# A change to a kernel

A Trainium2 kernel in Tile. Each change is traced through the code before it is run; then its result is given, and at the end why.

## The inputs

From the reference program:

~~~python
D_MODEL = 1024
BATCH = 1
SEQ = 2048
DEPTH = 1
DEC_BATCH = 1
DEC_SEQ = 64
PAST_LEN = 4096
CHUNK = 64
Q_BLOCK = 128
H_A = 4
DK_A = 64
DV_A = 2 * DK_A
W_A = H_A * DV_A
H_B = 4
DK_B = 128
DV_B = 128
W_B = H_B * DV_B
QK_A = H_A * 2 * DK_A
QK_B = H_B * DK_B
W_IN = 2 * QK_A + 2 * W_A + 2 * QK_B + 2 * W_B + 2 * D_MODEL
EPS = 1e-6
kernel_name = "hybrid_diffattn_retention_stream_step"
_drawn_inputs = setup_inputs
def setup_inputs(seed: int = 0) -> dict:
    key = jax.random.key(seed)
    ks = jax.random.split(key, 20)
    f32 = jnp.float32
    nrm = lambda k, shape: jax.random.normal(k, shape, f32)
    return {
        "x_prompt": nrm(ks[0], (BATCH, SEQ, D_MODEL)),
        "x_sample": nrm(ks[1], (DEC_BATCH, DEC_SEQ, D_MODEL)),
        "cache_k_diff": nrm(ks[2], (DEPTH, DEC_BATCH, PAST_LEN, H_A, 2, DK_A)),
        "cache_v_diff": nrm(ks[3], (DEPTH, DEC_BATCH, PAST_LEN, H_A, DV_A)),
        "state_ret": nrm(ks[4], (DEPTH, DEC_BATCH, H_B, DK_B, DV_B)),
        "norm_g": 1.0 + 0.02 * nrm(ks[5], (DEPTH, D_MODEL)),
        "w_in": nrm(ks[6], (DEPTH, D_MODEL, W_IN)) * D_MODEL ** -0.5,
        "b_gate": 0.01 * nrm(ks[7], (DEPTH, 2, D_MODEL)),
        "qn_g": 1.0 + 0.02 * nrm(ks[8], (DEPTH, DK_A)),
        "kn_g": 1.0 + 0.02 * nrm(ks[9], (DEPTH, DK_A)),
        "lam_q1": 0.1 * nrm(ks[10], (DEPTH, DK_A)),
        "lam_k1": 0.1 * nrm(ks[11], (DEPTH, DK_A)),
        "lam_q2": 0.1 * nrm(ks[12], (DEPTH, DK_A)),
        "lam_k2": 0.1 * nrm(ks[13], (DEPTH, DK_A)),
        "subln_g": 1.0 + 0.02 * nrm(ks[14], (DEPTH, DV_A)),
        "w_o_diff": nrm(ks[15], (DEPTH, W_A, D_MODEL)) * W_A ** -0.5,
        "w_o_ret": nrm(ks[16], (DEPTH, W_B, D_MODEL)) * W_B ** -0.5,
        "w_out": nrm(ks[17], (DEPTH, D_MODEL, D_MODEL)) * D_MODEL ** -0.5,
    }
def setup_inputs(seed=0):
    import zlib
    import numpy as np
    out = dict(_drawn_inputs(seed))
    spreads = {}
    factors = {'b_gate': 8.0, 'qn_g': 8.0, 'lam_q1': 8.0, 'lam_q2': 3.18, 'subln_g': 8.0}
    for name, (base, spread) in spreads.items():
        noise = np.random.default_rng([zlib.crc32(name.encode()), seed]).standard_normal(out[name].shape)
        drawn = base * np.exp(spread * noise) if base else spread * noise
        out[name] = __import__('jax').numpy.asarray(drawn.astype(out[name].dtype))
    for name, factor in factors.items():
        out[name] = (out[name] * factor).astype(out[name].dtype)
    return out
~~~

## The kernel

This version passes the check below. Parts that the changes do not touch are left out, as marked.

~~~python
from contextlib import ExitStack
import numpy as np
import concourse.bass as bass
import concourse.tile as tile
from concourse import mybir
F32 = mybir.dt.float32
F32R = mybir.dt.float32r
F16 = mybir.dt.float16
AF = mybir.ActivationFunctionType
ALU = mybir.AluOpType
AX = mybir.AxisListType
PSUM = bass.MemoryType.PSUM
T = 2048
NS = 64
TT = T + NS
D = 1024
KC = 8
PAST = 4096
EPS = 1e-6
SLOPES = [2.0 ** -2, 2.0 ** -4, 2.0 ** -6, 2.0 ** -8]
GAMMA = [1.0 - 2.0 ** (-5.0 - h) for h in range(4)]
KB_SCALE = 128.0 ** -0.5
GW = 264
FARW = 1920
NEAR0 = 384
ROWS = 10
BUFS = {"thi": 1, "tlo": 2, "ev": 3, "q": 2, "K": 4, "V": 4, "ath": 2, "atl": 2,
        "ws": 3, "w": 16, "r_o": 1, "r_sq": 1, "r_hi": 1, "r_lo": 1, "state": 1,
        "mm": 2, "s": 2, "at": 2, "pv": 1, "tp": 1,
        "oz": 7, "og": 8, "ga": 3, "gb": 3, "wst": 4, "mo": 4, "xr": 8, "cap": 6}
LAT = 250.0
SLACK = 400.0
PACE = 700.0
LATE = 1000.0
LAND = 2000.0
DMA_LAT = 2600.0
# ... lines 37 to 44 stand in the diff
HALVES = [[(a, 0, 0), (b, 0, 1), (b, 1, 0), (a, 1, 1)] for a, b in ((0, 1), (1, 0))]
class Res:
    def __init__(self, n):
        self.free = [0.0] * n
class Task:
    def __init__(self, gen, prio, seq):
        self.gen, self.prio, self.seq, self.wake = gen, prio, seq, 0.0
class Hybrid:
    def __init__(self, tc, ins, outs):
        self.tc = tc
        self.nc = tc.nc
        self.i = ins
        self.o = outs
        self.pe = self.act = self.dve = self.pool = self.dma = 0.0
        self.tasks = []
        self.seq = 0
        self.res = {k: Res(n) for k, n in BUFS.items()}
        self.res["row"] = Res(ROWS)
        self.live = {"z": 0, "w": 0, "r": 0}
        self.done = set()
    def spawn(self, gen, prio, zone=None):
        if zone:
            gen = self.counted(gen, zone)
            self.live[zone] += 1
        self.seq += 1
        self.tasks.append(Task(gen, prio, self.seq))
# ... lines 71 to 73 left out
    def loop(self):
        while self.tasks:
# ... lines 76 to 81 left out
            if best is None:
                self.pe = min(t.wake for t in self.tasks if not callable(t.wake))
                continue
# ... lines 85 to 98 left out
    def has(self, *tags):
        return all(self.res[t].free for t in tags)
# ... lines 101 to 108 left out
    def V(self, n, ready=0.0, rate=1.05):
        self.dve = max(self.dve, ready) + rate * n + 155
        return self.dve + LAT
# ... lines 112 to 118 left out
    def st(self, dst, src, nbytes=0):
# ... lines 120 to 143 left out
    def consts(self):
# ... lines 145 to 194 left out
        for _ in range(9):
# ... lines 196 to 198 left out
    def rsqrt_small(self, ms, n, ready):
# ... lines 200 to 211 left out
        for _ in range(3):
            self.tr = self.V(70, self.act)
        return y
    def xtiles(self, half):
        i = self.i
        t = [(i["x_prompt"][0, 1024 * half + 128 * j:1024 * half + 128 * j + 128, :], 128,
              j // 4, (j % 4) * 128) for j in range(8)]
        if half == 0:
            t.append((i["x_sample"][0], 64, 1, 512))
        return t
    def x_alloc(self, seg):
        xp = self.xp
        n = (512, 576)[seg]
        self.xh[seg] = xp.tile([128, KC, n], F32R, tag=f"xh{seg}", name=f"xh{seg}")
        self.xl[seg] = xp.tile([128, KC, n], F32R, tag=f"xl{seg}", name=f"xl{seg}")
    def x_prep(self):
        self.xq = []
        self.xin = []
        self.xfly = 0
        gn = tg = None
        yield from self.take("row")
        jk = self.row("xjk")
# ... lines 234 to 240 stand in the diff
            self.xq.append(None)
            tx = self.ld(xt, src, 4096 * r)
            if j == 0:
                yield from self.take("row")
                gz = self.row("gz")
                self.nc.vector.memset(gz[:, :512], 0.0)
                self.nc.gpsimd.memset(gz[:, 512:], 0.0)
                tg = self.ld(gz[0:1, :], self.i["norm_g"][0:1, :], 4096)
                self.ld(self.ident, self.i["c_ident"], 1 << 16)
                gn = [self.psum("s") for _ in range(2)]
                self.gz = (gz, tg)
            self.xin.append([xt, jk, gn, tx, tg, r, seg, col, left])
            yield self.pe
        yield lambda: left[0] == 0
        self.give("s", self.dve + LAT, 2)
        self.give("row", self.dve + LAT)
    def x_roots(self):
        nc = self.nc
        yield from self.take("row")
        self.dg = self.row("dg")
        for j in range(8):
            yield lambda: self.rooting < 2
# ... lines 263 to 268 left out
    def x_root(self, j, xt, t):
        nc = self.nc
        yield t
        st = self.sp.tile([128, 3], F32, tag="x_st", name="x_st")
# ... lines 273 to 291 left out
        self.rooted.append(t)
    def x_scaled(self):
        nc = self.nc
        for p in range(4):
            yield from self.take("row", 2)
            xT = [self.row("xT") for _ in range(2)]
# ... lines 298 to 323 left out
            self.xscaled.append((xT, t))
# ... lines 325 to 334 left out
                self.seg_free[seg] = None
                self.x_alloc(seg)
            yield t
            for k in range(2):
                for c in range(0, 4, 2):
                    ks = slice(4 * k + c, 4 * k + c + 2)
                    hi = self.xh[seg][:, ks, col:col + 256]
                    lo = self.xl[seg][:, ks, col:col + 256]
                    xk = xT[k][:, 256 * c:256 * c + 512].rearrange("p (c t) -> p c t", c=2)
                    nc.scalar.copy(hi, xk)
                    t2 = self.A(512, self.pe)
                    nc.vector.tensor_sub(lo, xk, hi.bitcast(F32))
                    t2 = self.V(612, t2)
                self.give("row", t2)
                yield self.act - PACE
            self.xt_ready += [t2, t2]
    def spread(self):
        gz, t = self.gz
        self.until(t)
        for k, ps in enumerate(self.xin[0][2]):
            yield from self.take("s")
# ... lines 356 to 362 stand in the diff
    def warm(self, n):
        ps = self.psum("at")
        for _ in range(n):
            self.nc.tensor.matmul(ps[:, 0:128], self.ones, self.ones, start=True, stop=True)
            self.P(512)
    def norm_sums(self, j):
        nc = self.nc
        xt, jk, gn, t, tg, r, seg, col, left = self.xin[j]
        st = self.sp.tile([128, 3], F32, tag="x_st", name="x_st")
        ss, ms, y = (st[:r, k:k + 1] for k in range(3))
        nc.scalar.activation(jk[:r], xt, AF.Square, accum_out=ss)
        self.xin[j] += [ss, ms, y, self.A(1024, max(self.pe, t), 190)]
    def norm_log(self, j):
        nc = self.nc
        ss, ms, y, t = self.xin[j][9:]
        nc.scalar.activation(y, ss, AF.Ln, scale=1.0 / D, bias=self.epst[:y.shape[0]])
        nc.scalar.activation(y, y, AF.Exp, scale=-0.5)
        self.A(1, 0, 100)
        self.xin[j].append(self.A(1, 0, 40))
    def norm_mean(self, j):
        ss, ms, y, t = self.xin[j][9:13]
        self.nc.vector.tensor_scalar(ms, ss, 1.0 / D, EPS, op0=ALU.mult, op1=ALU.add)
        self.V(100, t)
    def norm_root(self, j):
        nc = self.nc
        ss, ms, y, t, t2 = self.xin[j][9:]
        nc.vector.tensor_scalar(ms, y, y, ms, op0=ALU.mult, op1=ALU.mult)
        nc.vector.tensor_scalar(ms, ms, -0.5, 1.5, op0=ALU.mult, op1=ALU.add)
        nc.vector.tensor_scalar(y, y, ms, 128.0, op0=ALU.mult, op1=ALU.mult)
        for _ in range(3):
            self.V(60, t2)
    def norm_scale(self, j):
        xt, jk, gn, tx, tg, r, seg, col, left, ss, ms, y, t, t2 = self.xin[j]
        for k, g in enumerate(gn):
            sl = slice(512 * k, 512 * k + 512)
            self.nc.vector.scalar_tensor_tensor(out=xt[:, sl], in0=xt[:, sl], scalar=y, in1=g[:r],
# ... lines 399 to 405 stand in the diff
        for q in range(2):
            tag = "tp" if q == 0 else "pv"
            yield from self.take(tag)
            tp = self.psum(tag)
            for c in range(4):
                nc.tensor.transpose(tp[:, c * r:(c + 1) * r],
                                    xt[:, (4 * q + c) * 128:(4 * q + c + 1) * 128],
                                    self.ident[:r, :r])
                t = self.P(256)
            pv = tp[:, :4 * r].rearrange("p (c t) -> p c t", c=4)
            hi = self.xh[seg][:, 4 * q:4 * q + 4, col:col + r]
            lo = self.xl[seg][:, 4 * q:4 * q + 4, col:col + r]
            nc.scalar.copy(hi, pv)
            nc.vector.tensor_sub(lo, pv, hi.bitcast(F32))
            t2 = self.V(4 * r, self.A(4 * r, t))
            self.give(tag, t2)
            if r == 64:
# ... lines 423 to 430 stand in the diff
    def w_load(self):
        for half in range(2):
# ... lines 433 to 438 stand in the diff
                    pool = {"ws": self.wp, "ev": self.ep}.get(tag, self.ap)
                    if wide:
                        st = self.sb(pool, [128, 512], tag, "ws")
                        src = self.i["w_in"][0, 128 * q:128 * q + 128, c0:c0 + 512]
                    else:
                        st = self.sb(pool, [128, 2, 256], tag)
                        src = self.i["w_in"][0, 256 * q:256 * q + 256, c0:c0 + 256] \
                            .rearrange("(c p) n -> p c n", p=128)
                    t = self.ld(st, src, 1 << 18)
                    self.wst.append((st, t, tag))
                    self.wloads += 1
                    yield self.pe
# ... lines 451 to 457 stand in the diff
        u = q % 2 if shape[1:] == [2, 512] else 0
        if u == 0:
            for tag in tags:
                yield from self.take(tag)
            self.wroom = [self.sb(pool, shape, tag, n, F32R) for tag, n in zip(tags, ("wh", "wl"))]
        if not wide:
            return self.wroom, tags
        return [w[:, u] for w in self.wroom], tags if u == shape[1] - 1 else ()
    def w_split(self):
        yield lambda: self.opened
        while self.pieces:
            low = yield from self.w_piece(True)
            yield from low
    def w_piece(self, wait):
        wide, nw, q = self.pieces.pop(0)
        n = self.npiece = self.npiece + 1
        yield lambda: len(self.wst) > 0
        st, t, tag = self.wst.pop(0)
        (h, l), tags = yield from self.w_room(wide, nw, q)
        if wait and t > self.pe:
            yield t
        self.nc.scalar.copy(h, st)
        th = self.A(512, max(self.pe, t))
        return self.w_low(wide, n, st, h, l, th, tag, tags)
    def w_low(self, wide, n, st, h, l, t, tag, tags):
        th = t
        if n in (5, 7, 8):
            self.nc.vector.tensor_sub(l, st, h.bitcast(F32))
            t = self.V(512, t)
        else:
            self.nc.gpsimd.tensor_sub(l, st, h.bitcast(F32))
            t = self.G(512, t)
        self.give(tag, t)
        if wide:
            self.wq.append((h, l, t, tags, th))
        else:
            self.wq.append((h[:, 0], l[:, 0], t, (), th))
            self.wq.append((h[:, 1], l[:, 1], t, tags, th))
        yield self.pe
    def w_unit(self, us, c):
        if len(us) <= c:
            yield lambda: len(self.wq) > 0
            us.append(self.wq.pop(0))
        u = us[c]
        if u[2] > self.pe:
            yield u[2]
        return u
    def mm_group(self, ps, n, us, wsl, x, wfirst, last, between=None):
        nc = self.nc
        seg, xsl = x
        if ps.shape[0] == 64:
            both = self.both
        for c in range(KC):
            a, b, _, tags, _ = yield from self.w_unit(us, c)
# ... lines 512 to 526 left out
            if c == KC - 1 and ps.shape[0] == 64:
                self.xs_left -= 1
                if self.xs_left == 0:
                    self.give("row", self.pe + LAT)
            if c % 2 and c < KC - 1:
                yield self.pe
                if between:
                    yield from between(c)
    def opening(self, fin):
        nc = self.nc
        tiles = self.xtiles(0)
        self.seg_free = [None, None]
        self.x_alloc(0)
        self.x_alloc(1)
        yield from self.take("row")
        self.xs = self.sb(self.ap, [128, KC, 128], "row", "xs", F32R)
        self.xs_left = 4
        us, low = [], []
        yield lambda: len(self.xin) > 0
        self.norm_sums(0)
        self.norm_log(0)
        self.norm_mean(0)
# ... lines 549 to 564 stand in the diff
        yield from self.take("mm")
# ... lines 566 to 571 stand in the diff
                self.norm_log(2)
                self.norm_mean(2)
                self.norm_root(2)
                continue
            if not us:
                assert len(self.wq) == KC
                us += [self.wq.pop(0) for _ in range(len(self.wq))]
            h, l, t, _, th = us[c]
            x, w = (xl if k == "X" else xh)[:, c, :128], l if k == "L" else h
            self.until(t if k == "L" else th)
            nc.tensor.matmul(ps, x, w, start=(k, c) == ("H", 0), stop=(k, c) == ("L", KC - 1))
            self.P(512)
            if k == "L":
                yield self.pe
        self.spawn(fin(ps, 128, 1, 0, self.pe + LAT), 0, "w")
        self.norm_scale(2)
        self.opened = True
        for j in range(1, 9):
            def between(c):
                if c == 1 and j + 2 < 9:
                    yield lambda: len(self.xin) > j + 2
                    self.norm_sums(j + 2)
                    self.norm_log(j + 2)
                if c == 3 and j + 1 < 9:
                    if j + 2 < 9:
                        self.norm_mean(j + 2)
                        self.norm_root(j + 2)
                    yield from self.x_tile(j + 1)
                    if j + 2 < 9:
                        self.norm_scale(j + 2)
            src, r, seg, col = tiles[j]
            yield from self.take("mm")
            ps = self.both = self.psum("mm")
            self.until(self.xt_ready[j])
            yield from self.mm_group(ps[:r], 512, us, slice(0, 512), (seg, slice(col, col + r)), False,
                                     j == 8, between)
# ... lines 608 to 614 stand in the diff
        tiles = self.xtiles(half)
        per, n = (1, 512) if wide else (2, 256)
        for j0 in range(0, len(tiles), per):
            group = tiles[j0:j0 + per]
            yield from self.take("mm")
            ps = self.psum("mm")
            for u, (src, r, seg, col) in enumerate(group):
                if fresh:
                    yield lambda: len(self.xt_ready) > j0 + u
                    yield self.xt_ready[j0 + u]
                self.both = ps[:, :n]
                yield from self.mm_group(ps[:r, n * u:n * u + n], n, us, slice(0, n),
                                         (seg, slice(col, col + r)), False, j0 + u == len(tiles) - 1)
                if u < len(group) - 1:
                    yield self.pe
            t0 = 1024 * half + 128 * j0 if j0 < 8 else T
            self.spawn_fin(fin, ps, r, n * len(group), len(group), t0)
            yield self.pe
    def spawn_fin(self, fin, ps, r, n, nu, t0):
        t = self.pe + LAT
        done = fin(ps[:r, :n], r, nu, t0, t) if r == 128 else self.halves(ps[:, :n], n, t, fin, t0)
        self.spawn(done, 0, "w")
    def halves(self, ps, n, t, fin, t0):
        yield from self.take("ev")
        up = self.sb(self.ep, [128, 512], "ev", "up")[:, :n]
        self.nc.scalar.copy(up, ps)
        t = self.A(n, t)
        self.give("mm", t)
        yield t
        yield from self.take("tlo")
        dn = self.sb(self.ep, [128, 512], "tlo", "dn")[0:64, :n]
        t = self.ld(dn, up[64:128], 256 * n)
        yield t + 2000
        self.nc.vector.tensor_add(up[0:64], up[0:64], dn)
        t = self.V(n, t)
        self.give("tlo", t)
        yield from fin(up[0:64], 64, 1, t0, t, "ev")
    def rows_out(self, dst, src, nu, nbytes):
        if nu == 1:
            return self.st(dst, src, nbytes)
        return self.st(dst.rearrange("(u p) n -> p u n", u=nu), src.rearrange("p (u n) -> p u n", u=nu),
                       nu * nbytes)
    def fin_qk(self, which, g, nh=2):
        nc = self.nc
        ep = self.ep
        hs = slice(2 * g, 2 * g + nh)
        def fin(ps, r, nu, t0, t, bank="mm"):
# ... lines 662 to 737 left out
        def fin(ps, r, nu, t0, t, bank="mm"):
# ... lines 739 to 770 left out
        def fin(ps, r, nu, t0, t, bank="mm"):
# ... lines 772 to 780 left out
    def transposed(self, half, dst, d0, scale=None, grouped=True, final=False):
# ... lines 782 to 876 left out
    def load_head(self, half, h):
        ap = self.ap
        nu = half + 1
        ks = [[None] * nu for _ in range(2)]
        vs = [[None] * nu for _ in range(2)]
# ... lines 882 to 887 left out
                for j in range(2):
                    o = 64 * (j ^ c)
                    tk = self.ld(k[o:o + 64].bitcast(F32), self.kT[j][h, 64 * c:64 * c + 64, usl], 1 << 18)
                ks[c][u] = k
        for u in range(nu):
            usl = slice(1024 * u, 1024 * u + 1024)
            for j in range(2):
                yield from self.take("V")
                v = self.sb(ap, [128, 8, 128], "V", dt=F32R)
                tv = self.ld(v.bitcast(F32), self.vN[j][usl, 128 * h:128 * h + 128]
                             .rearrange("(t p) e -> p t e", p=128), 1 << 19)
                vs[j][u] = v
        self.heads.append((ks, vs, tk, tv))
    def load_q(self, h, p):
        t0 = 256 * p
        yield from self.take("q")
        q = self.sb(self.ap, [128, 4, 256], "q", dt=F32R)
        for j in range(2):
            qj = self.qT[j][h, :, t0:t0 + 256].rearrange("(c d) t -> d c t", c=2)
            for o in (0, 64):
                t = self.ld(q[o:o + 64, 2 * j:2 * j + 2].bitcast(F32), qj, 1 << 17)
# ... lines 909 to 924 stand in the diff
        if n <= 4:
            return [(0, nk)]
        if n > 8:
            m = [(0, 512), (512, 512)]
            return m + [(1024 + a, b) for a, b in self.chunks(nk - 1024)]
        last = 4 if n != 5 else 3
        return [(0, nk - 128 * last), (nk - 128 * last, 128 * last)]
    def attn_head(self, half, h):
        yield lambda: len(self.heads) > 0
        ks, vs, tk, tv = self.heads.pop(0)
        yield tk
        for p in range(4 * half, 4 * half + 4):
            yield lambda: len(self.qs) > 0
            q, tq = self.qs.pop(0)
            yield tq
            pair = {"n": 0, "rows": [None, None], "t": 0.0}
            for b in range(2):
                yield from self.qk_block(h, p, b, ks, q, pair)
            self.give("q", self.pe + LAT)
            self.spawn(self.at_pv(h, p, vs, tv, pair, p % 4 == 3), 1, "z")
        self.give("K", self.pe + LAT, 2 * (half + 1))
    def qk_block(self, h, p, b, ks, q, pair):
# ... lines 947 to 952 left out
        st = []
        for c in range(2):
            yield from self.take("row", nu)
            units = [self.row() for _ in range(nu)]
# ... lines 957 to 986 left out
            st.append((units, mx, t))
        self.spawn(self.softmax(st, nk, b, pair), 1, "z")
        yield self.pe
    def softmax(self, st, nk, b, pair):
# ... lines 991 to 994 left out
        for units, mx, t in st:
            us = [u[:, :min(1024, nk - 1024 * k)] for k, u in enumerate(units)]
            rows.append(us)
# ... lines 998 to 1004 left out
            ls.append(lp)
# ... lines 1006 to 1030 left out
    def at_pv(self, h, p, vs, tv, pair, last_pair):
# ... lines 1032 to 1039 left out
        done = [0.0]
        def mms(segs, ah, al, t2):
            if t2 > self.pe:
                yield t2
            for kt, s0, n in segs:
# ... lines 1045 to 1049 left out
                for _ in range(3):
                    done[0] = self.P(256)
            self.give("ath", done[0])
            self.give("atl", done[0])
            yield self.pe
        todo = None
        for kp in range(nkt // 2):
# ... lines 1057 to 1061 left out
            for kt in (2 * kp, 2 * kp + 1):
                s0 = w
                for b in range(2):
                    if last and b == 0 and kt == nkt - 1:
                        continue
# ... lines 1067 to 1070 left out
                segs.append((kt, s0, w - s0))
# ... lines 1072 to 1090 left out
        t = done[0]
# ... lines 1092 to 1095 left out
    def sample_attn(self):
# ... lines 1097 to 1106 left out
        for h in range(4):
# ... lines 1108 to 1119 left out
            units = [self.row() for _ in range(4)]
            both = [self.row("both") for _ in range(2)]
            tail = tails[:, 128 * (h % 2):128 * (h % 2) + 64]
            accs = sp.tile([128, 16], F32, tag="s_acc", name="s_acc", bufs=3)
            def mms(m, n, kh, kl, t):
# ... lines 1125 to 1130 left out
                for _ in range(3):
# ... lines 1132 to 1188 left out
            for m in range(8):
                u = units[m // 2][:, (m % 2) * 512:(m % 2) * 512 + 512]
                nc.scalar.activation(u, u, AF.Exp, bias=mx[:, m:m + 1], scale=-1.0, accum_out=lp[:, m:m + 1])
                te.append(self.A(512, t, 114))
# ... lines 1193 to 1198 left out
        yield lambda: self.n_spv == 4
# ... lines 1200 to 1211 left out
    def s_loader(self):
        self.vhl = []
        self.spawn(self.v_split(), 0, "z")
        for h in range(4):
            for m in range(8):
# ... lines 1217 to 1219 left out
                self.kns.append((kn, t))
                yield self.pe
            for m in (0, 4, 1, 5, 2, 6, 3, 7, 8):
# ... lines 1223 to 1229 left out
                self.vcs.append((vc, t))
                yield self.pe
    def v_split(self):
        nc = self.nc
        for m in 4 * [*range(9)]:
# ... lines 1235 to 1239 left out
            v = self.sb(self.ap, [128, 4, 2, 128], "V", "vhl", F32R)
# ... lines 1241 to 1247 left out
            self.vhl.append((v, t))
    def s_move(self, dst, src, t, moved):
        yield t
        moved.append(self.ld(dst, src, 1 << 18))
    def sample_pv(self, h, units, both, tail, tt, te, lp, oall, moved):
# ... lines 1253 to 1261 left out
        for _ in range(3):
# ... lines 1263 to 1265 left out
        ps = self.psum("s")
# ... lines 1267 to 1273 left out
        for _ in range(3):
# ... lines 1275 to 1279 left out
        for k in range(2):
# ... lines 1281 to 1287 left out
            tb.append(self.V(1134))
# ... lines 1289 to 1291 left out
        tb.append(self.V(64))
        yield from self.take("pv")
        pv = self.psum("pv")[:, :256]
        done = [0.0]
        def mms(m, nt, r, parts):
            for a, tag, t in parts:
# ... lines 1298 to 1300 left out
                for k in range(nt):
                    nc.tensor.matmul(pv, a[:r, 128 * k:128 * k + 128], v[:r, k].rearrange("p s e -> p (s e)"),
                                     start=m == 0 and k == 0 and tag == "ath", stop=m == 4)
                    done[0] = self.P(256)
                self.give(tag, done[0])
                self.give("V", done[0])
                yield self.pe
        todo = None
        for m in range(5):
# ... lines 1310 to 1324 left out
            for k, tag in enumerate(tags):
# ... lines 1326 to 1333 left out
                parts.append((a, tag, t2))
# ... lines 1335 to 1340 left out
        t = done[0]
# ... lines 1342 to 1349 left out
        self.n_spv += 1
# ... lines 1351 to 1356 left out
    def ret_block(self, k, t0, r, first):
# ... lines 1358 to 1370 left out
        if not first:
# ... lines 1372 to 1407 left out
        for h in range(4):
            oh = op[:, 128 * h:128 * h + 128]
            nc.tensor.matmul(oh, sm[:, h, :], vb[:, 128 * h:128 * h + 128], start=True, stop=first)
            to = self.P(512)
            if not first:
# ... lines 1413 to 1415 left out
        if first:
# ... lines 1417 to 1517 left out
    def load_wout(self):
# ... lines 1519 to 1523 left out
        for name, ps, k in (("b11", b11, 0), ("b21", b21, 0), ("t1", z, 0), ("t2", z, 1), ("t4", x, 0), ("t3", x, 1)):
            self.wb[name] = [p[:, k] for p in ps]
        for ct in range(4):
            for half in range(2):
                sl = slice(256 * half, 256 * half + 256)
                yield from self.take("wst", 3)
                st = [self.sb(pool, [128, 2, 256], "wst") for _ in range(3)]
# ... lines 1531 to 1576 left out
    def out_prep(self):
        pa = self.z3
        for br, name in enumerate(("w_o_diff", "w_o_ret")):
            for kp in range(2):
                h, l = (self.z3w.tile([128, 2, 1024], F32R, tag=f"{name}{n}{kp}", name=f"{name}{n}{kp}") for n in "hl")
                self.wo[br].append((h, l, {}))
# ... lines 1583 to 1602 left out
        yield lambda: all(self.ogs.values())
# ... lines 1604 to 1606 left out
    def y_load(self):
        for g in range(8):
# ... lines 1609 to 1612 left out
            for k, tag in enumerate(tags):
                yield from self.take(tag)
                a.append(self.sb(self.z4 if g % 2 else self.z3, [128, 2 * GW], tag, "ma")[:, :512])
                kh = 4 * (k % 2)
                t = self.ld(a[-1].rearrange("p (c t) -> p c t", c=4), self.mT[g, k // 2, :, kh:kh + 4, :], 1 << 18)
            self.ma.append((a, t, tags))
    def og_fin(self, on, z, t, og):
# ... lines 1620 to 1642 left out
        og.append((h, l, t))
# ... lines 1644 to 1660 left out
    def m_tile(self, g, br, ct, second, og):
# ... lines 1662 to 1666 left out
        ps = self.psum(tag)[:, :GW]
        for kt in range(4):
# ... lines 1669 to 1672 left out
            if u == 0 and len(og) == kp:
                yield lambda: self.ogs[g, br, kp]
                og.append(self.ogs[g, br, kp][0])
# ... lines 1676 to 1682 left out
            for _ in range(3):
# ... lines 1684 to 1714 left out
    def y_sums(self, g, a, t, tags):
# ... lines 1716 to 1720 left out
        s1, s2 = (self.sb(self.z3, [128, 2 * GW], "oz", "msum")[:, :512] for _ in range(2))
# ... lines 1722 to 1746 left out
    def y_split(self, g, a):
# ... lines 1748 to 1756 left out
        self.ya[g].append((h, l, t))
# ... lines 1758 to 1771 left out
    def y_quad(self, g):
        nc = self.nc
        q = {"g": g}
        for k, (bank, b, need, done) in enumerate(SEVEN):
            first = need is None
            if first:
# ... lines 1778 to 1783 left out
            yield lambda: len(self.ya[g]) > k
            h, l, t = self.ya[g][k]
            if t > self.pe:
                yield t
            ps = q[bank]
            wh, wl = self.wb[b]
            split = (g, k) == (7, 6)
            for ct in range(4):
                csl = slice(128 * ct, 128 * ct + 128)
                if b in self.wlast:
                    tw = self.wlast[b]
                    yield lambda: ct in tw
                    if tw[ct] > self.pe:
                        yield tw[ct]
                if split:
                    continue
                nc.tensor.matmul(ps, h[:, csl], wh[:, ct], start=first and ct == 0, stop=False, skip_group_check=True)
                nc.tensor.matmul(ps, h[:, csl], wl[:, ct], start=False, stop=False, skip_group_check=True)
                nc.tensor.matmul(ps, l[:, csl], wh[:, ct], start=False, stop=k > 3 and ct == 3, skip_group_check=True)
                for _ in range(3):
                    t = self.P(512)
                if ct < 3:
                    yield self.pe
            if split:
                for u in range(2):
                    cols = slice(256 * u, 256 * u + 256)
                    for ct in range(4):
                        csl = slice(128 * ct, 128 * ct + 128)
                        for a, w in ((h, wh), (h, wl), (l, wh)):
                            nc.tensor.matmul(ps[:, cols], a[:, csl], w[:, ct, cols], start=False,
                                             stop=w is wh and a is l and ct == 3, skip_group_check=True)
                            t = self.P(256)
                    self.spawn(self.y_last(q, ps, t, cols), 0)
                    yield self.pe
                return
            self.give("og", t, 2)
            self.spawn(getattr(self, done)(q, ps, bank, t), 0)
            yield self.pe
    def y_p1(self, q, ps, bank, t):
        nc = self.nc
        yield from self.take("cap")
        yield t
        q["p1"] = s1 = self.sb(self.z5, [128, 512], "cap")
        nc.scalar.copy(s1, ps)
        q["s1"] = t = self.A(512, t)
        yield lambda: q["g"] in self.xr
        xr, tx = self.xr[q["g"]]
        yield max(t, tx)
        nc.gpsimd.tensor_add(xr["21"], xr["21"], s1)
        q["x21"] = t = self.G(512, self.pe)
        yield lambda: "c1" in q
        self.give("cap", max(t, q["c1"]))
    def y_p6(self, q, ps, bank, t):
        nc = self.nc
        yield lambda: "s1" in q
        yield from self.take("cap")
        yield max(t, q["s1"])
# ... lines 1841 to 1847 left out
        q["x12"] = t = self.G(512, self.pe)
# ... lines 1849 to 1855 left out
        yield max(t, q["s1"])
        c1 = self.sb(self.z5, [128, 512], "cap")
        nc.vector.tensor_add(c1, ps, q["p1"])
        q["c1"] = t = self.V(512, t)
        yield lambda: "p5" in q
        nc.vector.tensor_add(c1, q["at"], c1)
        q["c22"] = t = self.V(512, max(t, q["p5"]))
        yield lambda: q["g"] in self.xr
        xr, tx = self.xr[q["g"]]
        yield max(t, tx)
        nc.gpsimd.tensor_add(xr["22"], xr["22"], c1)
        t = self.G(512, self.pe)
        self.give("cap", t)
        yield from self.y_out(q, 1, 1, t)
    def y_p2(self, q, ps, bank, t):
        yield lambda: q["g"] in self.xr
        yield from self.y_add(q, 0, 0, ps, bank, max(t, self.xr[q["g"]][1]))
    def y_p4(self, q, ps, bank, t):
        yield lambda: "x21" in q
        yield from self.y_add(q, 1, 0, ps, bank, max(t, q["x21"]))
    def y_p3(self, q, ps, bank, t):
        yield lambda: "x12" in q
        yield from self.y_add(q, 0, 1, ps, bank, max(t, q["x12"]))
    def y_last(self, q, ps, t, cols):
        yield lambda: "x12" in q
        yield max(t, q["x12"])
        x = self.xr[q["g"]][0]["12"]
        self.nc.vector.tensor_add(x[:, cols], ps[:, cols], x[:, cols])
        yield self.V(256, max(t, self.pe))
        t0 = 256 * q["g"]
        self.st(self.o["y_prompt"][0, t0:t0 + 128, 512 + cols.start:512 + cols.stop], x[:, cols], 1 << 17)
    def y_add(self, q, a, n, ps, bank, t):
        yield t
        x = self.xr[q["g"]][0][f"{a + 1}{n + 1}"]
        self.nc.vector.tensor_add(x, ps, x)
        t = self.V(512, t)
        self.give(bank, t)
        yield from self.y_out(q, a, n, t)
    def y_out(self, q, a, n, t):
        yield t
        t0 = 256 * q["g"] + 128 * a
        x = self.xr[q["g"]][0][f"{a + 1}{n + 1}"]
        t = self.st(self.o["y_prompt"][0, t0:t0 + 128, 512 * n:512 * n + 512], x, 1 << 18)
        q["out"] = max(q.get("out", 0), t)
        q["left"] = q.get("left", 4) - 1
        if q["left"] == 0:
            self.give("xr", q["out"], 4)
    def sample_split(self):
        nc = self.nc
        h, l = (self.ms[:, :, k] for k in range(2))
        nc.scalar.copy(h, self.msf)
        t = self.A(512, max(self.pe, self.msn))
        yield t
        nc.vector.tensor_sub(l, self.msf, h.bitcast(F32))
        self.t_ms = self.V(612, t)
    def y_sample(self):
        nc = self.nc
        yield lambda: all(len(w) == 4 for w in self.wlast.values())
# ... lines 1914 to 1961 left out
        self.spawn(self.x_rest(), 1)
        self.spawn(self.load_last(), 1)
        yield lambda: self.wout_left == 0
        if self.wready > self.pe:
            yield self.wready
        for g in range(8):
            if g == 5:
                self.spawn(self.sample_split(), 2)
            if g == 7:
                yield from self.y_sample()
            yield from self.y_quad(g)
    def w_stream(self):
        self.wq = []
        qa, ka, va, za, qb, kb, vb, zb, ga, gb = range(0, 5120, 512)
        gb = 5120
        fva = [(va + 256 * g, lambda half, g=g, f=f: self.natural(half, self.fin_va(g), f))
               for g in range(2) for f in (True, False)]
        fva, fva0 = fva[1::2], fva[0]
        fk = [(ka + 256 * g, lambda half, g=g: self.natural(half, self.fin_qk("k", g))) for g in range(2)]
        fq = [(qa + 256 * g, lambda half, g=g: self.natural(half, self.fin_qk("q", g))) for g in range(2)]
        m0, m1 = (None, "kqv0"), (None, "kqv1")
# ... lines 1983 to 1989 stand in the diff
                seq.append((base + 256 * g, lambda half, dst=dst, g=g, sc=sc:
                            self.transposed(half, dst, 2 * g, sc, False)))
        seq.append((None, "ret"))
        for base, dst, n in ((za, self.zaT, 2), (zb, self.zbT, 2), (ga, self.gaT, 4), (gb, self.gbT, 4)):
            for g in range(n):
                fin = base == gb and g == n - 1
                seq.append((base + 256 * g, lambda half, dst=dst, g=g, fin=fin:
                            self.transposed(half, dst, 2 * g, final=fin)))
        seqs = [f + seq for f in first]
        self.order = [[(c[0], len(c) > 2) for c in q if c[0] is not None] for q in seqs]
        self.xh, self.xl = [None, None], [None, None]
        self.pieces, nw = [], 0
        for c0, wide in self.order[0] + self.order[1]:
# ... lines 2003 to 2008 stand in the diff
        self.spawn(self.x_prep(), 0, "w")
        self.spawn(self.w_load(), 0, "w")
        self.spawn(self.w_split(), 0, "w")
        for half in range(2):
            for k, (c0, f, *_) in enumerate(seqs[half]):
                if c0 is None:
                    self.spawn(self.mark(f"{f}{half}"), 0)
                else:
                    yield from f(half)
                if half == 0 and k == len(seqs[0]) - 4:
                    self.xt_ready, self.rooted, self.rooting = [], [], 0
                    self.spawn(self.x_roots(), 1, "w")
                    self.spawn(self.x_scaled(), 1, "w")
                    self.spawn(self.x_split(), 1, "w")
        yield lambda: self.live["w"] == 0
        self.z2.close()
        self.z4 = self.es.enter_context(self.tc.tile_pool(name="p3b", bufs=1))
        self.msf = self.z4.tile([128, 8, 64], F32, tag="msf", name="msf")
        self.spawn(self.out_stream(), 8)
    def mark(self, name):
        yield lambda: True
        self.done.add(name)
# ... lines 2031 to 2037 stand in the diff
            self.spawn(self.h_loader(half), 0, "z")
            self.spawn(self.q_loader(half), 0, "z")
            for h in range(4):
                yield from self.attn_head(half, h)
                if half == 1 and h in RETB:
                    yield lambda: "ret1" in self.done
                    yield self.marks["ret1"] + 6000
                    yield from self.ret_some(*RETB[h])
            if half == 0:
                self.n_spv = 0
                yield from self.sample_attn()
                yield lambda: "ret0" in self.done and len(self.xscaled) == 4
                yield self.marks["ret0"] + 6000
                yield from self.ret_sample()
                yield from self.ret_some(0, 8)
        yield lambda: self.live["r"] == 0
        yield self.t_state
        self.st(self.o["ret_prompt"][0, 0].rearrange("h d e -> d h e"),
                self.state.rearrange("p (h e) -> p h e", h=4), 1 << 18)
        yield lambda: self.live["z"] == 0
        self.z1.close()
# ... lines 2059 to 2065 left out
    def run(self):
# ... lines 2067 to 2091 left out
        self.ya = [[] for _ in range(8)]
        ET = mybir.EngineType
        with tc.manual_schedule(engines=MANUAL(ET)):
# ... lines 2095 to 2101 left out
            self.warm(8)
# ... lines 2103 to 2112 left out
def ORD(va0, va, k, q, m0, m1):
    return [va0, k[0], q[0], m0, va[1], k[1], q[1], m1]
# ... lines 2115 to 2144 left out
def kernel(**inputs):
# ... lines 2146 to 2162 left out
    return tuple(r.results[0][f"out_{n}_dram"] for n, _ in _OUTS)
~~~

## The check

Each version is built for the chip and then run in the instruction-level simulator with its race detector on. The run must end, and the outputs must be finite and agree with the reference within bounds. A version can fail by a data race, a semaphore race, a deadlock, NaN or inf, wrong values, a read of memory that it has not written, or a refusal by the build. The simulator fills memory that was never written with NaN and refuses most reads of bytes that still belong to an earlier tile. Tile gives a tile its slot at its first write; tiles of one tag take their slots in the order in which the code first writes them, while other ready work may be reordered; a deadlock over slots is found when the kernel is built.

## Change 1, to the kernel above

~~~diff
--- before.py
+++ after.py
@@ -37,8 +37,8 @@
 QUANT = 6
 XFLY = 3
 STAGE = ["ws", "ws", "ws", "ath", "ath", "atl", "atl", "ev"]
-OPENING = [(k[0], int(k[1])) for k in ("H0 X0 H1 X1 H2 X2 L0 H3 X3 L1 H4 X4 L2 T1 H5 X5 L3 H6 X6 L4 "
-                                       "H7 X7 L5 L6 L7").split()]
+OPENING = [(k[0], int(k[1])) for k in ("H0 H1 W1 X0 X1 L0 L1 W1 H2 X2 H3 X3 H4 X4 L2 T1 H5 X5 L3 "
+                                       "L4 H6 X6 H7 X7 L5 L6 L7").split()]
 SEVEN = [("mm", "b11", None, "y_p1"), ("s", "t2", None, "y_p6"), ("at", "t1", None, "y_p5"),
          ("s", "t3", "u2", "y_p7"), ("mm", "b21", "s1", "y_p2"), ("s", "t4", "c1", "y_p4"),
          ("at", "b22", "c22", "y_p3")]
@@ -234,7 +234,7 @@
         tiles = self.xtiles(0)
         left = [len(tiles)]
         for j, (src, r, seg, col) in enumerate(tiles):
-            yield lambda: self.xfly < XFLY and (j < 2 or self.wloads >= 8)
+            yield lambda: self.xfly < XFLY and self.wloads >= (0, 2, 8)[min(j, 2)]
             self.xfly += 1
             yield from self.take("row")
             xt = self.row("xt")[:r]
@@ -356,7 +356,7 @@
             self.nc.tensor.matmul(ps, self.ones, gz[:, 512 * k:512 * k + 512], start=True, stop=True)
             t = self.P(2048)
         self.give("row", t)
-        self.warm(2)
+        self.warm(3)
         self.xin[0][4] = t
     def until(self, t):
         self.pe = max(self.pe, t)
@@ -399,7 +399,7 @@
                                                 op0=ALU.mult, op1=ALU.mult)
         self.xq[j] = (xt, self.V(1300, max(t2, self.xin[0][4])), r, seg, col)
         left[0] -= 1
-    def x_tile(self, j, mid=None):
+    def x_tile(self, j):
         nc = self.nc
         xt, t, r, seg, col = self.xq[j]
         self.until(t)
@@ -423,8 +423,6 @@
                 for k, part in enumerate((hi, lo)):
                     nc.gpsimd.tensor_copy(self.xs[:, 4 * q:4 * q + 4, 64 * k:64 * k + 64], part)
                     t2 = self.G(256, t2)
-            if q == 0 and mid:
-                yield from mid()
         self.give("row", t)
         self.xfly -= 1
         self.xt_ready.append(t2)
@@ -433,6 +431,8 @@
             for c0, wide in self.order[half]:
                 for q in range(8 if wide else 4):
                     tag = STAGE[q] if self.wloads < 8 else "ws"
+                    if self.wloads == 2:
+                        yield lambda: len(self.xin) > 1
                     if self.wloads == 8:
                         yield lambda: len(self.xt_ready) > 4
                     yield from self.take(tag)
@@ -451,7 +451,9 @@
     def w_room(self, wide, nw, q):
         if not wide:
             tags, pool, shape = ("w", "w"), self.wp, [128, 2, 256]
-        elif nw in (0, 2):
+        elif nw in (0, 2, 4):
+            if nw == 4:
+                yield lambda: self.n_spv == 4
             tags, pool, shape = ("K", "V"), self.ap, [128, 2, 512]
         else:
             tags, pool, shape = ("w", "w"), self.wp, [128, 1, 512]
@@ -549,16 +551,20 @@
         self.norm_root(0)
         yield from self.spread()
         self.norm_scale(0)
+        for _ in range(2):
+            low.append((yield from self.w_piece(False)))
+        for g in low:
+            yield from g
+        yield from self.x_tile(0)
+        self.warm(3)
         yield lambda: len(self.xin) > 1
         self.norm_sums(1)
+        self.norm_log(1)
         self.norm_mean(1)
-        def first():
-            yield from (yield from self.w_piece(False))
-        yield from self.x_tile(0, first)
-        self.norm_log(1)
         self.norm_root(1)
         self.norm_scale(1)
-        for _ in range(7):
+        low = []
+        for _ in range(6):
             low.append((yield from self.w_piece(False)))
         for g in low:
             yield from g
@@ -566,6 +572,9 @@
         ps = self.psum("mm")
         xh, xl = self.xh[0], self.xl[0]
         for k, c in OPENING:
+            if k == "W":
+                self.warm(c)
+                continue
             if k == "T":
                 yield from self.x_tile(1)
                 self.norm_sums(2)
@@ -608,7 +617,7 @@
             self.spawn_fin(fin, ps, r, 512, 1, 128 * j if j < 8 else T)
             yield self.pe
     def natural(self, half, fin, fresh=False, wide=False):
-        if fresh and wide:
+        if fresh and wide and half == 0:
             yield from self.opening(fin)
             return
         us = []
@@ -909,16 +918,16 @@
         self.qs.append((q, t))
     def q_loader(self, half):
         for h in range(4):
-            yield from self.head_in(half, h)
+            yield from self.head_in(half, h, ("kqv{}0", "q{}1"))
             for p in range(4 * half, 4 * half + 4):
                 yield from self.load_q(h, p)
-    def head_in(self, half, h):
-        k = f"kqv{h // 2}{half}"
+    def head_in(self, half, h, names):
+        k = names[half].format(h // 2)
         yield lambda: k in self.done
         yield self.marks[k] + 9000
     def h_loader(self, half):
         for h in range(4):
-            yield from self.head_in(half, h)
+            yield from self.head_in(half, h, ("kqv{}0", "kv1"))
             yield from self.load_head(half, h)
     def chunks(self, nk):
         n = nk // 128
@@ -1983,7 +1992,7 @@
         wva = (va, lambda half: self.natural(half, self.fin_va(0, 4), True, True), True)
         wk = (ka, lambda half: self.natural(half, self.fin_qk("k", 0, 4), False, True), True)
         wq = (qa, lambda half: self.natural(half, self.fin_qk("q", 0, 4), False, True), True)
-        first = ([wva, wk, wq, m0, m1], ORD(fva0, fva, fk, fq, m0, m1))
+        first = ([wva, wk, wq, m0, m1], [wva, wk, (None, "kv"), fq[0], (None, "q0"), fq[1], (None, "q1")])
         seq = [(vb, lambda half: self.natural(half, self.fin_vb(), False, True), True)]
         for base, dst, n, sc in ((qb, self.qbT, 2, None), (kb, self.kbT, 2, KB_SCALE)):
             for g in range(n):
@@ -2003,6 +2012,7 @@
             self.pieces += [(wide, nw, q) for q in range(8 if wide else 4)]
             nw += wide
         self.npiece = 0
+        self.n_spv = 0
         self.opened = False
         self.wst = []
         self.wloads = 0
@@ -2031,7 +2041,7 @@
         self.marks[name] = self.pe
     def z_stream(self):
         for half in range(2):
-            yield lambda: f"kqv0{half}" in self.done
+            yield lambda: ("kqv00", "kv1")[half] in self.done
             if half == 0:
                 self.attn_tables()
             self.heads, self.qs = [], []
~~~

### Trace

1. The hunks in order.
- `OPENING`: new order, plus two `W1` entries; PSUM tags "mm" and "at".
- `x_prep`: x tile 1 now waits for `wloads >= 2`, later tiles for 8.
- `spread`: `warm(3)` for `warm(2)`; tag "at".
- `x_tile`: the `mid` callback and its call go.
- `w_load`: a wait for `len(self.xin) > 1` at the third load.
- `w_room`: `nw == 4` moves to tags "K"/"V" after `n_spv == 4`.
- `opening`: two weight pieces before `x_tile(0)`, six after; `norm_log(1)` moves up; `W` branch.
- `natural`: the opening runs only for half 0.
- `head_in` and the loaders: new mark names.
- `w_stream`: half 1 becomes wide va, wide k, then narrow q; `n_spv = 0` is added.
- `z_stream`: half 1 waits for "kv1".

2. `OPENING`, counted by hand. H: 0 1 2 3 4 5 6 7. X: 0 1 2 3 4 5 6 7. L: 0 1, 2, 3, 4, 5 6 7. Each of the 24 products appears once. `start=(k, c) == ("H", 0)` still meets the first matmul, and `stop` at L7 still meets the last. `W1` parses to ("W", 1), and the new branch continues before `us[c]` or the operand choice is reached. The sum is unchanged but for its order.

3. Does a `W1` inside the open "mm" group damage the partial sum? `warm` writes `ps = self.psum("at")` with `start=True`. The Trainium skill's PSUM page says that a first matmul clears written-bits over its own 2 KiB bank and the quadrants written, and nothing else. "at" and "mm" are separate tiles in padded banks, so the H0, H1 sums keep their bits. The "at" tile is never read, so no unwritten read arises. With more `warm` calls, "at" (2 slots) is reused; the earlier writer is an earlier matmul on the same engine, so that wait is always met.

4. Do the load gates lock each other? `(0, 2, 8)[min(j, 2)]`: j = 0 needs 0 loads, so x tile 0 goes out at once. `w_load` makes loads 0 and 1 with no condition but their "ws" slots (3 in `BUFS`). On the third trip `wloads == 2`, and it waits for `len(self.xin) > 1`. x tile 1 needs `wloads >= 2`, now true, and `xfly` is 1 < 3. It appends to `xin`; `w_load` goes on to 8, and x tile 2 follows. Rows by then: xjk, xt0, gz, xs, xt1, which is 5 of 10. No cycle.

5. The opening itself. Two `w_piece(False)` calls consume loads 0 and 1, which exist without `xin[1]`. For `nw = 0`, q = 0 allocates `wroom`, q = 1 returns its tags. Their `w_low` generators are drained, putting 2 entries on `wq`. `x_tile(0)` reads `self.xq[0]`, set by `norm_scale(0)` just above. Then 6 more pieces, n = 3 to 8, with `low = []` so that no drained generator is used again. `assert len(self.wq) == KC` sees 2 + 6 = 8, and `w_split` cannot add any while `opened` is False.

6. `norm_log(1)` before `norm_mean(1)`: `norm_log` unpacks `xin[j][9:]`, four entries after `norm_sums`, and appends a fifth. `norm_mean` takes `[9:13]`, still four. `norm_root` takes `[9:]`, five. `norm_log` writes `y` from `ss`; `norm_mean` writes `ms` from `ss`. The values are the same either way. `norm_scale(1)` uses `xin[0][4]`, set in `spread`, earlier.

7. Is `xin[2]` there when the T entry calls `norm_sums(2)` without a wait? Its gate is `wloads >= 8`, true once the eighth piece is on `wst`. After that come six yields from `w_low`, three from L0, L1, L2, and the takes in `x_tile(1)`. One turn of `x_prep` suffices. The selection lines of `loop` are left out, but the L yields before T1 are again three, and six drains precede them. No fault is shown.

8. Numbering of wide pieces. Half 0: va 0, k 1, q 2, vb 3. Narrow pieces do not advance `nw`. Half 1: va 4, k 5, then narrow q, vb 6. So `nw == 4` is exactly the half-1 va. Tiles are `[128, 2, 512]`, 4096 bytes per partition; "V" as `[128, 8, 128]` is also 4096. Four pairs fit "K": 4 and "V": 4.

9. Can `yield lambda: self.n_spv == 4` hang? `n_spv` rises in `sample_pv`, spawned from `sample_attn`, which follows the half-0 heads. Those need "kqv00" and "kqv10", both marked before the half-1 pieces are opened. All half-0 pieces come earlier in `self.pieces`, so w_split's block starves only half 1. The next wait, `len(self.xscaled) == 4`, depends on x tasks: `x_split` frees rows once `seg_free` is set by half-0 matmuls, not by half-1 weights. `self.n_spv = 0` in `w_stream` precedes the first use; the later zeroing in `z_stream` precedes the sample work. No cycle closes here.

10. Who else takes "K"/"V" while the half-1 va weights hold them? The sample's `v_split` makes its 36 takes for four heads; all have been consumed by the count of 4. `h_loader(1)` is spawned only after "kv1", which follows the whole va and k groups. Each `take` in `w_room` still waits for a free slot, so leftovers of `at_pv` are covered. The giving lines of `mm_group` (512 to 526) are left out; the same tags path serves `nw` 0 and 2.

11. `natural(1, ..., True, True)`: `per, n = 1, 512`, 8 groups, j0 = 0..7. Each waits for `len(self.xt_ready) > j0 + u`; `x_split` adds two at a time, to 8. The fin is called with nu = 1, r = 128, t0 = 1024 + 128·j0, up to 1920. This is the call form that the opening uses for `fin_va(0, 4)`, and half 0's wide k and q use the same loop. No 64-row tile exists in half 1, so `halves` is not entered.

12. Mark names. `mark(f"{f}{half}")` gives "kqv00", "kqv10", "kv1", "q01", "q11". `"kqv{}0".format(h // 2)` gives the first two; "kv1" formats to itself; `"q{}1"` gives the last two. Every awaited name is produced. While attention waits for q01, `w_stream` needs "w", "ws" and "mm", which attention does not take, so it should advance.

13. Could the K loads of half 1 be issued before the K stores? The loader waits `self.marks[k] + 9000` after the last wide k group. "mm" has 2 slots, so at most two fins are outstanding at the mark. Half 0's q uses the same margin behind the same `fin_qk(…, 0, 4)`. Each wide group is 24 matmuls of 512 columns, as much work as the former pair of 256. The body of fin (662 to 737) is left out, so this stays a margin of time, not a proof.

14. Weighing: no certain fault was found. The riskiest new access is the half-1 va weights in "K"/"V"; `yield lambda: self.n_spv == 4` and the later "kv1" gate close it on both sides. The remaining doubt is the 9000 margin of step 13 and the hidden scheduler. The forecast is a pass.

Verdict before the run: it passes the check (chance of passing: 82 in 100).

### Result

The version produced NaN or inf.

~~~text
NonfiniteError: kT0_59 has 8192 nan elements, 12.5%
~~~

## Trying a fix

The message's 8192 elements are 64 partitions by 128 tokens; 12.5% makes the read 65536, the 64 by 1024 slice that `load_head` takes from `kT[j]`. So one token tile's K store was not yet issued, most likely the last of half 1. Step 13 raised this risk and trusted `self.marks[k] + 9000`. That is modelled time after the matmuls, not completion of a fin. The change set it off with "kv1", directly behind wide k; formerly a q group stood between. A repair can wait for the fins and any tasks they spawn. The mark is the common place: the "kqv", "q" and "ret" marks rest on the same margin, and the opening's directly spawned first V fin can join the record.

~~~diff
--- before.py
+++ after.py
@@ -63,5 +63,21 @@
         self.live = {"z": 0, "w": 0, "r": 0}
         self.done = set()
+        self.fin_box = None
+        self.fin_boxes = []
+    def boxed(self, gen, box):
+        while True:
+            self.fin_box = box
+            try:
+                wake = next(gen)
+            except StopIteration:
+                break
+            finally:
+                self.fin_box = None
+            yield wake
+        box[0] -= 1
     def spawn(self, gen, prio, zone=None):
+        if self.fin_box is not None:
+            self.fin_box[0] += 1
+            gen = self.boxed(gen, self.fin_box)
         if zone:
             gen = self.counted(gen, zone)
@@ -593,5 +609,5 @@
             if k == "L":
                 yield self.pe
-        self.spawn(fin(ps, 128, 1, 0, self.pe + LAT), 0, "w")
+        self.spawn_fin(fin, ps, 128, 512, 1, 0)
         self.norm_scale(2)
         self.opened = True
@@ -643,5 +659,9 @@
         t = self.pe + LAT
         done = fin(ps[:r, :n], r, nu, t0, t) if r == 128 else self.halves(ps[:, :n], n, t, fin, t0)
+        box = [0]
+        self.fin_boxes.append(box)
+        self.fin_box = box
         self.spawn(done, 0, "w")
+        self.fin_box = None
     def halves(self, ps, n, t, fin, t0):
         yield from self.take("ev")
@@ -2023,5 +2043,5 @@
             for k, (c0, f, *_) in enumerate(seqs[half]):
                 if c0 is None:
-                    self.spawn(self.mark(f"{f}{half}"), 0)
+                    self.spawn(self.mark(f"{f}{half}", list(self.fin_boxes)), 0)
                 else:
                     yield from f(half)
@@ -2036,6 +2056,6 @@
         self.msf = self.z4.tile([128, 8, 64], F32, tag="msf", name="msf")
         self.spawn(self.out_stream(), 8)
-    def mark(self, name):
-        yield lambda: True
+    def mark(self, name, boxes=()):
+        yield lambda: not any(box[0] for box in boxes)
         self.done.add(name)
         self.marks[name] = self.pe
~~~

Each mark now waits for every fin recorded before it, children included, so the half-1 K and V stores are issued before `load_head` reads them. No on-chip space is added. The new risk is a wait cycle if a left-out fin depends on attention behind the mark, or a store issued outside the fin. A later fault in the new order may also have been hidden. Neither is indicated by the printed lines, so a pass is more likely. Chance of passing: 77 in 100.

The patched version passed the check.

The pass, in the simulator and not on a chip, confirms that `load_head` no longer runs ahead of its stores; it names neither the tile nor the half, and tests the opening hunk and child tracking only together. This cures the fault. That the K stores are issued inside the fins or their children rests on left-out lines; the pass agrees with it. The 9000 now starts after the fins. The "ret" marks have another margin: `yield self.marks["ret1"] + 6000`. Whether `transposed` reaches `spawn_fin` is left out.

## Why change 1 failed

The rule follows from dependencies being recorded in the order in which the code emits instructions: a DRAM load waits only for stores emitted before it. Before the change, `ORD` kept a q group between `k[1]` and `m1`.

A chip would be harmed too (not run): the load fetches stale HBM bytes. The Trainium skill's DMA page orders a dependent read only by the first DMA's completion semaphore.

The trace in hindsight. Step 13 asked the right question, called the 9000 "a margin of time, not a proof", and step 14 still forecast a pass.

Its support did not hold. "Half 0's q uses the same margin" is true but compares unlike reads: `load_q` takes 256 tokens at a time with two "q" slots, so the last tokens are fetched late, while `load_head` takes 1024 tokens in one load, the newest tile included. In half 0, k also has the whole wide q group between it and its mark; half 1 now has no q group there.

"At most two fins are outstanding" does not follow from two "mm" slots: a finish may give its bank back before it stores, as `halves` does right after its copy. Half 1 does not enter `halves`, and the body of `fin` is left out, so the number pending there is not shown. Even two pending stores would be enough to fail.

Step 12 checked that each mark name is produced, not what it guarantees: `mark` recorded `self.pe` and counted no store. In the patched version the mark first waits for the recorded fins, which supplies that guarantee.

To carry over. When a change moves a mark that gates loads of DRAM scratch, check that every producer's store has been emitted before the load, by the order of the code or by a counted completion, not by a modelled delay. Compare how much each reader fetches at once before borrowing another reader's margin.
